# Finer-grained start-up loads and hi/lo weight splits shared between ScalarE and VectorE, a GpSimd rope wait, and a reworked final-norm tail

A Trainium2 kernel in raw Bass, reviewed for correctness before it was run.

## The reference

~~~python
import jax, jax.numpy as jnp
from jax import lax
import numpy as np
D_MODEL = 1024
BATCH = 1
SEQ = 512
DEPTH = 1
ATT_HEADS = 8
ATT_HEAD_DIM = 64
ATT_WIDTH = ATT_HEADS * ATT_HEAD_DIM
ROPE_FRACTION_DIV = 4
ATT_ROPE_DIM = ATT_HEAD_DIM // ROPE_FRACTION_DIV
ROPE_THETA = 500000.0
IDX_HEADS = 4
IDX_DIM = 64
IDX_ROPE_DIM = IDX_DIM // ROPE_FRACTION_DIV
TOPK_MAX = 256
Q_BLOCK = 128
RET_HEADS = 4
RET_QK_DIM = 64
RET_V_DIM = 128
RET_QK_WIDTH = RET_HEADS * RET_QK_DIM
RET_V_WIDTH = RET_HEADS * RET_V_DIM
RET_CHUNK = 128
RET_THETA = 10000.0
MIX_WIDTH = ATT_WIDTH + RET_V_WIDTH
SPLITS = (ATT_WIDTH, ATT_WIDTH, ATT_WIDTH, ATT_WIDTH,
          IDX_HEADS * IDX_DIM, IDX_DIM, IDX_HEADS,
          RET_QK_WIDTH, RET_QK_WIDTH, RET_V_WIDTH, RET_V_WIDTH)
IN_WIDTH = 4 * ATT_WIDTH + IDX_HEADS * IDX_DIM + IDX_DIM + IDX_HEADS + 2 * RET_QK_WIDTH + 2 * RET_V_WIDTH
EPS = 1e-6
kernel_name = "hymba_dsa_retention_gated_layer"
def rms_norm(x, g):
    xf = x.astype(jnp.float32)
    y = xf * lax.rsqrt(jnp.mean(xf * xf, axis=-1, keepdims=True) + EPS)
    return (y * g.astype(jnp.float32)).astype(x.dtype)
def rotary(x, pos, rot_dim, theta):
    half = rot_dim // 2
    inv = 1.0 / (theta ** (jnp.arange(half, dtype=jnp.float32) / half))
    ang = pos.astype(jnp.float32)[:, None] * inv[None, :]
    cos = jnp.cos(ang)[:, None, :]
    sin = jnp.sin(ang)[:, None, :]
    xr = x[..., :rot_dim].astype(jnp.float32)
    x1, x2 = xr[..., :half], xr[..., half:]
    rot = jnp.concatenate([x1 * cos - x2 * sin, x2 * cos + x1 * sin], axis=-1).astype(x.dtype)
    return jnp.concatenate([rot, x[..., rot_dim:]], axis=-1)
def dsa_attention(q, k, v, q_idx, k_idx, w_idx, topk):
    B, S, H, hd = q.shape
    n_blocks = S // Q_BLOCK
    s_pos = jnp.arange(S)
    k_idx_f = k_idx.astype(jnp.float32)
    def block(i):
        start = i * Q_BLOCK
        qb = lax.dynamic_slice_in_dim(q, start, Q_BLOCK, axis=1)
        qib = lax.dynamic_slice_in_dim(q_idx, start, Q_BLOCK, axis=1)
        wb = lax.dynamic_slice_in_dim(w_idx, start, Q_BLOCK, axis=1)
        t = start + jnp.arange(Q_BLOCK)
        logits = jnp.einsum('bqhd,bsd->bqhs', qib.astype(jnp.float32), k_idx_f) * (IDX_DIM ** -0.5)
        score = jnp.einsum('bqh,bqhs->bqs', wb.astype(jnp.float32) * (IDX_HEADS ** -0.5),
                           jax.nn.relu(logits))
        causal = s_pos[None, :] <= t[:, None]
        score = jnp.where(causal[None], score, -jnp.inf)
        _, sel = lax.top_k(score, topk)
        valid = sel <= t[None, :, None]
        kg = jax.vmap(lambda kb, ib: kb[ib])(k, sel)
        vg = jax.vmap(lambda vb, ib: vb[ib])(v, sel)
        att = jnp.einsum('bqhd,bqkhd->bhqk', qb.astype(jnp.float32),
                         kg.astype(jnp.float32)) * (hd ** -0.5)
        att = jnp.where(valid[:, None], att, -jnp.inf)
        p = jax.nn.softmax(att, axis=-1)
        out = jnp.einsum('bhqk,bqkhd->bqhd', p, vg.astype(jnp.float32))
        return out.astype(q.dtype)
    outs = lax.map(block, jnp.arange(n_blocks))
    return outs.transpose(1, 0, 2, 3, 4).reshape(B, S, H, hd)
def retention(q, k, v):
    B, S, H, dk = q.shape
    dv = v.shape[-1]
    C = RET_CHUNK
    N = S // C
    gamma = 1.0 - 2.0 ** (-5.0 - jnp.arange(H, dtype=jnp.float32))
    log_g = jnp.log(gamma)
    qf = q.astype(jnp.float32).reshape(B, N, C, H, dk)
    kf = (k.astype(jnp.float32) * (dk ** -0.5)).reshape(B, N, C, H, dk)
    vf = v.astype(jnp.float32).reshape(B, N, C, H, dv)
    idx = jnp.arange(C, dtype=jnp.float32)
    diff = idx[:, None] - idx[None, :]
    decay = jnp.where(diff[None] >= 0,
                      jnp.exp(log_g[:, None, None] * jnp.maximum(diff, 0.0)[None]), 0.0)
    scores = jnp.einsum('bnihd,bnjhd->bnhij', qf, kf) * decay[None, None]
    inner = jnp.einsum('bnhij,bnjhe->bnihe', scores, vf)
    zeta = jnp.exp(log_g[:, None] * (C - 1.0 - idx)[None, :])
    kv = jnp.einsum('bnjhd,hj,bnjhe->bnhde', kf, zeta, vf)
    g_chunk = jnp.exp(log_g * C)[None, :, None, None]
    def step(state, kv_n):
        return state * g_chunk + kv_n, state
    _, r_prev = lax.scan(step, jnp.zeros((B, H, dk, dv), jnp.float32), kv.transpose(1, 0, 2, 3, 4))
    r_prev = r_prev.transpose(1, 0, 2, 3, 4)
    xi = jnp.exp(log_g[:, None] * (idx + 1.0)[None, :])
    cross = jnp.einsum('bnihd,hi,bnhde->bnihe', qf, xi, r_prev)
    out = (inner + cross).reshape(B, S, H, dv)
    out = out * lax.rsqrt(jnp.mean(out * out, axis=-1, keepdims=True) + EPS)
    return out.astype(q.dtype)
def setup_inputs(seed: int = 0) -> dict:
    key = jax.random.key(seed)
    kx, kg, kin, kout, kf = jax.random.split(key, 5)
    x = jax.random.normal(kx, (BATCH, SEQ, D_MODEL), jnp.float32)
    norm_gain = 1.0 + 0.02 * jax.random.normal(kg, (DEPTH, D_MODEL), jnp.float32)
    w_in = jax.random.normal(kin, (DEPTH, D_MODEL, IN_WIDTH), jnp.float32) * (D_MODEL ** -0.5)
    w_out = jax.random.normal(kout, (DEPTH, MIX_WIDTH, D_MODEL), jnp.float32) * (MIX_WIDTH ** -0.5)
    final_gain = 1.0 + 0.02 * jax.random.normal(kf, (D_MODEL,), jnp.float32)
    return {"x": x, "norm_gain": norm_gain, "w_in": w_in, "w_out": w_out, "final_gain": final_gain}
def reference(x, norm_gain, w_in, w_out, final_gain):
    B, S, _ = x.shape
    pos = jnp.arange(S)
    topk = min(TOPK_MAX, S // 4)
    split_points = np.cumsum(SPLITS)[:-1].tolist()
    h = x
    for layer in range(DEPTH):
        u = rms_norm(h, norm_gain[layer])
        z = jnp.einsum('bsd,de->bse', u, w_in[layer])
        (q_a, k_a, v_a, g_a, q_i, k_i, w_i, q_r, k_r, v_r, g_r) = jnp.split(z, split_points, axis=-1)
        q_a = rotary(q_a.reshape(B, S, ATT_HEADS, ATT_HEAD_DIM), pos, ATT_ROPE_DIM, ROPE_THETA)
        k_a = rotary(k_a.reshape(B, S, ATT_HEADS, ATT_HEAD_DIM), pos, ATT_ROPE_DIM, ROPE_THETA)
        v_a = v_a.reshape(B, S, ATT_HEADS, ATT_HEAD_DIM)
        q_i = rotary(q_i.reshape(B, S, IDX_HEADS, IDX_DIM), pos, IDX_ROPE_DIM, ROPE_THETA)
        k_i = rotary(k_i.reshape(B, S, 1, IDX_DIM), pos, IDX_ROPE_DIM, ROPE_THETA)[:, :, 0, :]
        y_a = dsa_attention(q_a, k_a, v_a, q_i, k_i, w_i, topk).reshape(B, S, ATT_WIDTH)
        y_a = y_a * jax.nn.silu(g_a)
        q_r = rotary(q_r.reshape(B, S, RET_HEADS, RET_QK_DIM), pos, RET_QK_DIM, RET_THETA)
        k_r = rotary(k_r.reshape(B, S, RET_HEADS, RET_QK_DIM), pos, RET_QK_DIM, RET_THETA)
        v_r = v_r.reshape(B, S, RET_HEADS, RET_V_DIM)
        y_r = retention(q_r, k_r, v_r).reshape(B, S, RET_V_WIDTH)
        y_r = y_r * jax.nn.silu(g_r)
        mix = jnp.concatenate([y_a, y_r], axis=-1)
        h = h + jnp.einsum('bse,ed->bsd', mix, w_out[layer])
    return rms_norm(h, final_gain)
_drawn_inputs = setup_inputs
def setup_inputs(seed=0):
    import zlib
    import numpy as np
    out = dict(_drawn_inputs(seed))
    spreads = {}
    factors = {'norm_gain': 2.987, 'final_gain': 2.874}
    for name, (base, spread) in spreads.items():
        noise = np.random.default_rng([zlib.crc32(name.encode()), seed]).standard_normal(out[name].shape)
        drawn = base * np.exp(spread * noise) if base else spread * noise
        out[name] = __import__('jax').numpy.asarray(drawn.astype(out[name].dtype))
    for name, factor in factors.items():
        out[name] = (out[name] * factor).astype(out[name].dtype)
    return out
~~~

## The kernel before

This version passed the check below.

Parts that the change does not touch are left out, as marked.

~~~python
from contextlib import ExitStack
import numpy as np
import concourse.bass as bass
from concourse import mybir
F32 = mybir.dt.float32
F32R = mybir.dt.float32r
ALU = mybir.AluOpType
ACT = mybir.ActivationFunctionType
P = 128
SEQ, D_MODEL = 512, 1024
MT = SEQ // P
KT = D_MODEL // P
HEADS, HD = 8, 64
ATT_W = HEADS * HD
IDX_HEADS, IDX_DIM = 4, 64
ROPE_HALF = HD // 4 // 2
ROPE_THETA = 500000.0
TOPK = min(256, SEQ // 4)
RH, RQK, RV = 4, 64, 128
RET_THETA = 10000.0
RET_HALF = RQK // 2
EPS = 1e-6
MASKED = -1e30
TAKEN = -3e38
NEVER = -2e38
IDX_W = IDX_HEADS * IDX_DIM + IDX_DIM + IDX_HEADS
BASE = 4 * ATT_W
CHUNKS = [("idx", BASE, IDX_W), ("q", 0, ATT_W), ("k", ATT_W, ATT_W), ("v", 2 * ATT_W, ATT_W),
# ... lines 29 to 32 left out
NCH = len(CHUNKS)
CW = 512
OUT_CH = D_MODEL // CW
KH = KT // 2
KQ = 2
QS = KT // KQ
UNITS = QS * (NCH + OUT_CH)
RAW, RING = 3, 6
GROUPS = NCH * MT
OUT_PIECES = [(m, n * CW, CW) for n in range(OUT_CH) for m in range(MT)]
OUT_PIECES[-1:] = [(MT - 1, D_MODEL - CW + w, CW // 2) for w in (0, CW // 2)]
OUT_GROUPS = len(OUT_PIECES)
LEFT = 5 * P
C_V, C_RQK, C_RV, C_RG, C_AG = 3, 4, 5, 6, 7
ATT0 = MT * C_RQK
PAIRS = HEADS // 2
STEPS = MT * PAIRS
RET0 = MT * C_RG
TOPK0 = 6
ROUNDS = TOPK // 8
WARM_UP = 9
TAB_WIDTHS = [("att_cos", MT * ROPE_HALF), ("att_sin", MT * 2 * ROPE_HALF),
              ("ret_cos", MT * RET_HALF), ("ret_sin", MT * 2 * RET_HALF), ("decay", RH * P),
              ("xi", 2 * P), ("zeta", RH), ("g_chunk", 2), ("causal", P)]
TAB, TAB_W = {}, 0
for name, width in TAB_WIDTHS:
    TAB[name] = (TAB_W, TAB_W + width)
    TAB_W += width
TAB_EARLY = TAB["att_sin"][1]
IDX_ROW = 6 * IDX_DIM + IDX_HEADS
NORM = KT
FIRST_ROW = SEQ + IDX_W
def tables():
    t = np.zeros((P, TAB_W), np.float32)
# ... lines 67 to 126 left out
def hymba_layer(nc, x, w_in, w_out, final_gain, table, first, out):
    with ExitStack() as ctx:
        def sb(name, shape, dt=F32):
            return ctx.enter_context(nc.sbuf_tensor(name, shape, dt))
        def sem(name):
            return ctx.enter_context(nc.semaphore(name))
# ... lines 133 to 140 left out
        with nc.sbuf_tensor("k_stack", [P, HEADS, SEQ], F32R) as k_stack:
# ... lines 142 to 145 left out
        with nc.sbuf_tensor("idx_z", [P, MT, IDX_ROW], F32) as idx_z:
# ... lines 147 to 149 left out
        with nc.sbuf_tensor("idx_stack", [P, IDX_HEADS + 2, SEQ], F32R) as idx_stack:
# ... lines 151 to 184 left out
        ret_ms, ret_r, rcoef = small[:, 56:60], small[:, 60:64], small[:, 64:68]
        out_ms, out_ms1, out_rstd = small[:, 92:92 + OUT_GROUPS], small[:, 76:80], small[:, 80:84]
        minus_half, ms_eps = small[:, 84:88], small[:, 88:92]
        x_again = retT[:, 0:4, :]
        fgain = retT[:, 4:6, :].rearrange("p a c -> p (a c)")
        bank = [ctx.enter_context(nc.psum_tensor(f"bank{i}", [P, 512], F32)) for i in range(8)]
        proj_ps, score_ps, trans_ps, att_ps, mid_ps = bank[0:2], bank[2:4], bank[4:6], bank[6], bank[7]
        idx_ps = bank[2:6]
        def sems(names):
            return [sem(n) for n in names.split()]
        tab_early_in, tab_in, fgain_in, left_stored, right_stored = sems(
            "tab_early_in tab_in fgain_in left_stored right_stored")
        first0_in, first1_in = sems("first0_in first1_in")
        rows_in = [sem(f"rows_in{m}") for m in range(MT)]
        first_unit_in = [None] + [sem(f"first_unit_in{u}") for u in range(1, QS)]
        raw_in = [sem(f"raw_in{i}") for i in range(RAW)]
        again_in = [sem(f"again_in{i}") for i in range(4)]
        warm_up_zero, ident_zero, ident_done, warmed, minus_half_done = sems(
            "warm_up_zero ident_zero ident_done warmed minus_half_done")
        xhi_done, xlo_done, whi_first, wlo_first = sems("xhi_done xlo_done whi_first wlo_first")
        sq_even, sq_odd, rstd_done, hrstd_done = sems("sq_even sq_odd rstd_done hrstd_done")
        whi_done, wlo_done, w_used, proj_done, z_done, z_scaled = sems(
            "whi_done wlo_done w_used proj_done z_done z_scaled")
        rope_step, rope_done, t_done, t_evac, qx_done = sems("rope_step rope_done t_done t_evac qx_done")
        idx_lo_done, idx_mm, relu_done, score_step, round_step, mask_done = sems(
            "idx_lo_done idx_mm relu_done score_step round_step mask_done")
        klo_done, q_hi_done, q_rest_done, q_lo_done, qk_done, max_done, negmax_done, exp_done = sems(
            "klo_done q_hi_done q_rest_done q_lo_done qk_done max_done negmax_done exp_done")
        pt_done, pt_evac, pv_done, att_step, y_att_psum, att_mixed = sems(
            "pt_done pt_evac pv_done att_step y_att_psum att_mixed")
        tanh_done, rgate_done, agate_psum = sems("tanh_done rgate_done agate_psum")
        q_pad_zeroed, q_padded = sems("q_pad_zeroed q_padded")
        state_zeroed, st_mm, st_evac, kv_mm, state_step = sems("state_zeroed st_mm st_evac kv_mm state_step")
        ret_mm, ret_sq, ret_step, y_ret_psum, ret_mixed = sems("ret_mm ret_sq ret_step y_ret_psum ret_mixed")
        mixT_mm, mixhi_done, mixlo_done = sems("mixT_mm mixhi_done mixlo_done")
        h_part, h_added, h_gained, h_sq, h_step, left_ready, right_ready = sems(
            "h_part h_added h_gained h_sq h_step left_ready right_ready")
        def T(name):
            lo, hi = TAB[name]
            return tab[:, lo:hi]
        def z_bank(g):
            return bank[g] if g < MT else proj_ps[g % 2]
        def idx_t_ps(m):
            return bank[(4, 5, 6, 3)[m]]
        def ring_slot(u):
            return (u - QS) % RAW, (u - QS) // RAW + 1
        def raw_unit(u):
            w = unit_source(u, w_in, w_out)[1]
            if u < QS:
                lo = (NORM if KQ * u < KH else 0) + KQ * u % KH * FIRST_ROW
                both = first_in[KQ * u // KH][:, lo:lo + KQ * FIRST_ROW]
                return both.rearrange("p (k c) -> p k c", k=KQ)[:, :, SEQ:]
            return w_raw[:, ring_slot(u)[0], :].rearrange("p (k c) -> p k c", k=KQ)[:, :, 0:w]
        def split_unit(t, u):
            w = unit_source(u, w_in, w_out)[1]
            return t[:, u % RING, :].rearrange("p (k c) -> p k c", k=KQ)[:, :, 0:w]
        block = ctx.enter_context(nc.Block())
        def cols(b):
            return (b + 1) * P
        @block.sync
        def _(sp):
            def load_unit(u):
                if u >= QS + RAW:
                    sp.wait_ge(wlo_done, u - RAW + 1)
                sp.dma_start(raw_unit(u), unit_source(u, w_in, w_out)[0]).then_inc(raw_in[ring_slot(u)[0]], 16)
            def load_rows(m):
                sp.dma_start(x_rows[m], x[0, m * P:(m + 1) * P, :]).then_inc(rows_in[m], 16)
            cut = NORM + FIRST_ROW
            sp.dma_start(first_in[0][:, 0:cut], first[:, 0:cut]).then_inc(first0_in, 16)
            sp.dma_start(first_k[1], first[:, cut:cut + FIRST_ROW]).then_inc(first1_in, 16)
            for u in range(1, QS):
                lo = KQ * u % KH * FIRST_ROW + (NORM if KQ * u < KH else 0)
                a = NORM + KQ * u * FIRST_ROW
                sp.dma_start(first_in[KQ * u // KH][:, lo:lo + KQ * FIRST_ROW],
                             first[:, a:a + KQ * FIRST_ROW]).then_inc(first_unit_in[u], 16)
            load_unit(QS)
            load_unit(QS + 1)
            load_rows(0)
            load_rows(1)
            load_rows(3)
            load_unit(QS + 2)
            sp.dma_start(tab[:, 0:TAB_EARLY], table[:, 0:TAB_EARLY]).then_inc(tab_early_in, 16)
            load_unit(QS + 3)
            load_rows(2)
            sp.dma_start(tab[:, TAB_EARLY:], table[:, TAB_EARLY:]).then_inc(tab_in, 16)
            for u in range(2 * QS, UNITS):
                load_unit(u)
            sp.wait_ge(ret_mm, MT)
            sp.dma_start(x_again[:, 0, :], x[0, 0:P, 0:CW]).then_inc(again_in[0], 16)
            sp.dma_start(fgain, final_gain.rearrange("(a d) -> a d", a=1).broadcast_to([P, D_MODEL])).then_inc(fgain_in, 16)
            for i in range(1, OUT_CH * MT):
                n, m = i // MT, i % MT
                if i >= 4:
                    sp.wait_ge(h_gained, i - 3)
                    sp.wait_ge(h_sq, i - 3)
                sp.dma_start(x_again[:, i % 4, :], x[0, m * P:(m + 1) * P, n * CW:(n + 1) * CW]).then_inc(again_in[i % 4], 16)
            for m in range(MT):
                sp.wait_ge(left_ready, m + 1)
                sp.dma_start(out[0, m * P:(m + 1) * P, 0:LEFT], h_out[:, m, 0:LEFT]).then_inc(left_stored, 16)
            sp.wait_ge(left_stored, 16 * MT)
            sp.wait_ge(right_stored, 16 * MT)
        @block.tensor
        def _(pe):
            pe.wait_ge(warm_up_zero, 1)
            for i in range(WARM_UP):
                pe.matmul(proj_ps[0][:, 0:P], th[:, 0:P], th[:, 0:P], start=True, stop=True)
            def first_products(u, kk):
                k = KQ * u + kk
                pe.wait_ge(xhi_done, k + 1)
                if k == 0:
                    pe.wait_ge(whi_first, 1)
                else:
                    pe.wait_ge(whi_done, u + 1)
                for m in range(MT):
                    pe.matmul(z_bank(m)[:, 0:IDX_W], xT_hi[:, k, m * P:(m + 1) * P], split_unit(w_hi, u)[:, kk, :],
                              start=k == 0, stop=False)
                pe.wait_ge(xlo_done, k + 1)
                if k == 0:
                    pe.wait_ge(wlo_first, 1)
                else:
                    pe.wait_ge(wlo_done, u + 1)
                for m in range(MT):
                    o, t = z_bank(m)[:, 0:IDX_W], slice(m * P, (m + 1) * P)
                    pe.matmul(o, xT_hi[:, k, t], split_unit(w_lo, u)[:, kk, :], start=False, stop=False)
                    mm = pe.matmul(o, xT_lo[:, k, t], split_unit(w_hi, u)[:, kk, :], start=False, stop=False)
                return mm
            def last_products(u, m):
                o, t = z_bank(m)[:, 0:IDX_W], slice(m * P, (m + 1) * P)
                for kk in range(KQ):
                    k = KQ * u + kk
                    pe.matmul(o, xT_hi[:, k, t], split_unit(w_hi, u)[:, kk, :], start=False, stop=False)
                    pe.matmul(o, xT_hi[:, k, t], split_unit(w_lo, u)[:, kk, :], start=False, stop=False)
                    mm = pe.matmul(o, xT_lo[:, k, t], split_unit(w_hi, u)[:, kk, :], start=False, stop=k == KT - 1)
                mm.then_inc(proj_done, 1)
            def proj(g, q):
# ... lines 320 to 325 left out
                if q == 0:
# ... lines 327 to 334 left out
                    elif g >= GROUPS + 2:
                        pe.wait_ge(h_added, g - 2 - GROUPS + 1)
                    if g >= GROUPS:
                        pe.wait_ge(mixlo_done, 2 * (m + 1))
                pe.wait_ge(wlo_done, u + 1)
                o = proj_ps[g % 2][:, 0:w]
                hi = w_hi[:, u % RING, :].rearrange("p (k c) -> p k c", k=KQ)
# ... lines 342 to 407 left out
            def scores(s):
                b, p = s // PAIRS, s % PAIRS
                pe.wait_ge(klo_done, MT)
                pe.wait_ge(q_lo_done, b + 1)
                pe.wait_ge(q_rest_done, b + 1)
                for hh in range(2):
# ... lines 414 to 462 left out
            pe.wait_ge(xlo_done, KT)
            pe.wait_ge(wlo_done, QS)
            for m in range(MT):
                last_products(QS - 1, m)
# ... lines 467 to 500 left out
        def _(act):
            def split_hi(u):
                if u >= QS:
                    act.wait_ge(raw_in[ring_slot(u)[0]], 16 * ring_slot(u)[1])
                if u >= RING:
# ... lines 506 to 508 left out
                    else:
                        act.wait_ge(w_used, (QS - 1) * c + q + 1)
                act.activation(split_unit(w_hi, u), raw_unit(u), ACT.Copy).then_inc(whi_done, 1)
            def x_hi(k):
                act.activation(xT_hi[:, k, :], xT_raw[k], ACT.Copy, scale=gain[:, k:k + 1]).then_inc(xhi_done, 1)
            def square_x(m):
                act.wait_ge(rows_in[m], 16)
                if m:
                    act.wait_ge(sq_even, 1)
                act.activation(squares[0], x_rows[m], ACT.Square, scale=D_MODEL ** -0.5,
                               accum_out=ssq[:, m:m + 1]).then_inc(sq_even, 1)
            act.wait_ge(ident_done, 1)
            act.activation(junk[:, 0:1], ident[:, 0:1], ACT.Exp).then_inc(warmed, 1)
            act.wait_ge(first0_in, 16)
            x_hi(0)
            act.activation(split_unit(w_hi, 0)[:, 0, :], raw_unit(0)[:, 0, :], ACT.Copy).then_inc(whi_first, 1)
            act.wait_ge(first1_in, 16)
            x_hi(1)
            act.activation(split_unit(w_hi, 0)[:, 1, :], raw_unit(0)[:, 1, :], ACT.Copy).then_inc(whi_done, 1)
            for u in range(1, QS):
                act.wait_ge(first_unit_in[u], 16)
                x_hi(KQ * u)
                x_hi(KQ * u + 1)
                split_hi(u)
            def project_out(g):
                c, m = g // MT, g % MT
                act.wait_ge(proj_done, g + 1)
                if c == 0:
                    k0, k1 = 4 * IDX_DIM, 5 * IDX_DIM
                    act.activation(idx_z[:, m, 0:k1], z_bank(g)[:, 0:k1], ACT.Copy)
                    act.activation(idx_z[:, m, k1:IDX_ROW], z_bank(g)[:, k0:IDX_W], ACT.Copy).then_inc(z_done, 1)
                    return
                if c == 1 and m % 2 == 0:
# ... lines 542 to 545 left out
                if i is not None:
                    if i >= MT + 2:
                        act.wait_ge(t_done, i - 1)
                    act.activation(zt[:, g % 2, :], src[:, :], ACT.Copy, scale=scale).then_inc(z_done, 1)
                elif c in (C_V, C_RV):
                    dst = (v_att if c == C_V else v_ret)[:, m, :]
                    act.activation(dst, src[:, :], ACT.Copy, scale=scale).then_inc(z_done, 1)
                else:
                    i = g - MT * C_RG
# ... lines 555 to 558 left out
                    else:
                        act.wait_ge(rope_done, 4 * MT)
                    act.activation(th[:, :], src[:, :], ACT.Tanh, scale=half_rstd[:, m:m + 1]).then_inc(tanh_done, 1)
            def transposed_out(g):
                i = transposed(g)
# ... lines 564 to 568 left out
                if c == 0:
                    ps = idx_t_ps(m)
                    for hh in range(2):
                        act.activation(idx_q[0:64, hh::2, t], ps[64 * hh:64 * hh + 64, 0:2 * P].rearrange(
                            "p (a t) -> p a t", a=2), ACT.Copy)
                    act.activation(idx_kh[:, t], ps[:, 2 * P:3 * P], ACT.Copy).then_inc(t_evac, 1)
                    return
                if c == 2:
# ... lines 577 to 584 left out
                dst = {1: qT, C_RQK: retT[:, 0:4, :]}[c][:, :, t]
                act.activation(dst, src, ACT.Copy).then_inc(t_evac, 1)
            def relus(b):
                for h in range(IDX_HEADS):
# ... lines 589 to 603 left out
            def exps(s):
# ... lines 605 to 608 left out
                for hh in range(2):
                    pr = prob[:, hh, 0:cols(b)]
                    act.activation(pr, pr, ACT.Exp, bias=neg_max[:, hh:hh + 1], scale=HD ** -0.5,
                                   accum_out=den[:, b % 2, 2 * p + hh:2 * p + hh + 1]).then_inc(exp_done, 1)
            def probT_out(s):
                b = s // PAIRS
                for hh in range(2):
# ... lines 616 to 618 left out
                    elif hh == 0:
                        act.wait_ge(score_step, 5 * (MT - 1))
                    act.activation(probT[:, hh, 0:cols(b)], trans_ps[hh][:, 0:cols(b)], ACT.Copy).then_inc(pt_evac, 1)
            def ret_squares(n):
                act.wait_ge(ret_mm, n + 1)
                if n == 0:
                    act.wait_ge(warmed, 1)
                for h in range(RH):
# ... lines 627 to 629 left out
                    act.activation(junk[:, h * RV:(h + 1) * RV], mid_ps[:, h * RV:(h + 1) * RV], ACT.Square, scale=RV ** -0.5,
                                   accum_out=ret_ms[:, h:h + 1]).then_inc(ret_sq, 1)
            def mix_hi(m):
                act.wait_ge(proj_done, GROUPS - MT + m + 1)
                for half in range(2):
                    act.wait_ge(mixT_mm, 2 * m + half + 1)
                    act.activation(xT_hi[:, KH * half:KH * (half + 1), m * P:(m + 1) * P],
                                   trans_ps[half][:, :].rearrange("p (k t) -> p k t", k=KH), ACT.Copy).then_inc(mixhi_done, 1)
            split_hi(QS)
            split_hi(QS + 1)
# ... lines 640 to 647 left out
            for g in range(MT, GROUPS + OUT_GROUPS):
# ... lines 649 to 671 left out
                if next_block is not None:
                    block_q_rest(next_block)
                if RET0 <= g < RET0 + 2 * MT and (g - RET0) % 2 == 1:
                    ret_squares((g - RET0) // 2)
                if g >= GROUPS:
                    i = g - GROUPS
                    act.wait_ge(h_added, i + 1)
                    if i:
                        act.wait_ge(h_sq, i)
                    else:
                        act.wait_ge(ret_sq, RH * MT)
                    m, c0, w = OUT_PIECES[i]
                    complete = c0 + w == D_MODEL
                    tile, c0 = c0 // CW * MT + m, c0 % CW
                    act.activation(junk[:, 0:w], x_again[:, tile % 4, c0:c0 + w], ACT.Square,
                                   scale=D_MODEL ** -0.5, accum_out=out_ms[:, i:i + 1]).then_inc(h_sq, 1)
                    if complete:
                        right = h_out[:, m, LEFT:D_MODEL]
                        act.wait_ge(h_gained, i + 1)
                        act.wait_ge(h_step, 2 * m + 2)
                        act.activation(right, right, ACT.Copy, scale=out_rstd[:, m:m + 1]).then_inc(right_ready, 1)
                        act.wait_ge(right_ready, m + 1)
                        act.dma_start(out[0, m * P:(m + 1) * P, LEFT:D_MODEL], right).then_inc(right_stored, 16)
        @block.gpsimd
        def _(pool):
            step = 0
            def xi_times_q(m):
                t = slice(m * P, (m + 1) * P)
                pool.wait_ge(t_evac, 3 * MT + m + 1)
                pool.tensor_tensor(qxT[:, :, t], qrT[:, :, t], T("xi").rearrange("p (a t) -> p a t", a=2),
                                   ALU.mult).then_inc(qx_done, 1)
            def chain(ins):
                nonlocal step
                step += 1
                ins.then_inc(rope_step, 1)
                return step
            def rsqrt(out, ms, eps_at, done, count, more=None):
                n = ms.shape[1]
                if more is None:
                    pool.tensor_scalar(eps_at, ms, EPS, None, ALU.add).then_inc(done, 1)
                else:
                    pool.tensor_scalar(eps_at, ms, more, EPS, ALU.add, ALU.add).then_inc(done, 1)
                pool.wait_ge(done, count + 1)
                pool.tensor_tensor(out, eps_at, minus_half[:, 0:n], ALU.pow).then_inc(done, 1)
                pool.wait_ge(done, count + 2)
            pool.memset(ident, 0.0).then_inc(ident_zero, 1)
# ... lines 718 to 720 left out
            pool.memset(q_pad[:, :, :, :], 0.0).then_inc(q_pad_zeroed, 1)
            pool.memset(minus_half, -0.5).then_inc(minus_half_done, 1)
            pool.wait_ge(minus_half_done, 1)
            def x_rstd(pair):
# ... lines 725 to 727 left out
                rsqrt(rstd[:, c], ssq[:, c], ms_eps[:, c], rstd_done, 2 * pair)
                pool.tensor_scalar(half_rstd[:, c], rstd[:, c], 0.5, None, ALU.mult).then_inc(hrstd_done, 1)
            x_rstd(0)
            for pair in range(2):
# ... lines 732 to 747 left out
                pool.wait_ge(rope_step, last)
                pool.tensor_tensor(z[:, :, :, 0:2 * ROPE_HALF], ta, tb, ALU.add).then_inc(rope_done, 2)
            for g in range(MT, GROUPS):
                i = transposed(g)
# ... lines 752 to 759 left out
                ta = rope_a[:, 0:heads * 2 * half].rearrange("p (h s e) -> p h s e", h=heads, s=2)
                tb = rope_b[:, 0:heads * 2 * half].rearrange("p (h s e) -> p h s e", h=heads, s=2)
                cos = T("ret_cos" if ret else "att_cos")[:, m * half:(m + 1) * half]
                sin = T("ret_sin" if ret else "att_sin")[:, 2 * m * half:2 * (m + 1) * half]
                cos = cos.rearrange("p (h e) -> p h e", h=1).broadcast_to([P, heads, half])
                sin = sin.rearrange("p (h s e) -> p h s e", h=1, s=2)
                if ret:
                    pool.wait_ge(tab_in, 16)
                zg = g + 1
                pool.wait_ge(z_done, zg)
                pool.wait_ge(rope_done, i)
                for s in range(2):
                    chain(pool.tensor_tensor(ta[:, :, s, :], z[:, :, s, :], cos, ALU.mult))
                    last = chain(pool.tensor_tensor(tb[:, :, s, :], z[:, :, 1 - s, :],
                                                    sin[:, :, s, :].broadcast_to([P, heads, half]), ALU.mult))
                pool.wait_ge(rope_step, last)
                add = pool.tensor_tensor(z, ta, tb, ALU.add)
                if c in (1, 2):
                    add.then_inc(rope_done, 1)
                    continue
                last = chain(add)
                pool.wait_ge(rope_step, last)
                pool.tensor_tensor(kz[:, m, :].rearrange("p (h d) -> p h d", h=RH), z4[:, RH:2 * RH, :],
                                   T("zeta").rearrange("p (h d) -> p h d", d=1).broadcast_to([P, RH, RQK]),
                                   ALU.mult).then_inc(rope_done, 1)
                if m:
                    xi_times_q(m - 1)
# ... lines 787 to 802 left out
            for n in range(MT):
                if n < MT - 1:
                    pad_q(n + 1)
                pool.wait_ge(ret_sq, RH * (n + 1))
                rsqrt(ret_r, ret_ms, ms_eps, ret_step, 3 * n)
                if n:
                    pool.wait_ge(y_ret_psum, n)
                pool.tensor_scalar(rcoef, ret_r, half_rstd[:, n:n + 1], None, ALU.mult).then_inc(ret_step, 1)
                pool.wait_ge(ret_step, 3 * n + 3)
            for m in range(MT):
                pool.wait_ge(h_sq, MT + m + 1)
                left, right = out_ms[:, m:m + 1], out_ms[:, MT + m:MT + m + 1]
                if m == MT - 1:
                    pool.tensor_tensor(right, right, left, ALU.add).then_inc(h_part, 1)
                    pool.wait_ge(h_part, 1)
                    left = out_ms[:, OUT_GROUPS - 1:OUT_GROUPS]
                    pool.wait_ge(h_sq, OUT_GROUPS)
                rsqrt(out_rstd[:, m:m + 1], left, out_ms1[:, m:m + 1], h_step, 2 * m, right)
        @block.vector
        def _(dve):
            def split_lo(u):
                dve.wait_ge(whi_done, u + 1)
                dve.tensor_tensor(split_unit(w_lo, u), raw_unit(u), split_unit(w_hi, u).bitcast(F32),
                                  ALU.subtract).then_inc(wlo_done, 1)
            dve.memset(th[:, 0:P], 0.0).then_inc(warm_up_zero, 1)
            def x_lo(k):
                dve.wait_ge(xhi_done, k + 1)
                dve.scalar_tensor_tensor(out=xT_lo[:, k, :], in0=xT_raw[k], scalar=gain[:, k:k + 1],
                                         in1=xT_hi[:, k, :].bitcast(F32), op0=ALU.mult,
                                         op1=ALU.subtract).then_inc(xlo_done, 1)
            def square_x(m):
                dve.wait_ge(rows_in[m], 16)
                if m > 1:
                    dve.wait_ge(sq_odd, 1)
                dve.tensor_tensor_reduce(out=squares[1], in0=x_rows[m], in1=x_rows[m], scale=1.0 / D_MODEL,
                                         scalar=0.0, op0=ALU.mult, op1=ALU.add, accum_out=ssq[:, m:m + 1]).then_inc(sq_odd, 1)
            def scale_z(m):
                dve.wait_ge(z_done, m + 1)
                dve.wait_ge(hrstd_done, m // 2 + 1)
                dve.tensor_scalar(idx_z[:, m, :], idx_z[:, m, :], rstd[:, m:m + 1], None, ALU.mult).then_inc(z_scaled, 1)
            def first_lo(kk):
                dve.tensor_tensor(split_unit(w_lo, 0)[:, kk, :], raw_unit(0)[:, kk, :],
                                  split_unit(w_hi, 0)[:, kk, :].bitcast(F32), ALU.subtract).then_inc(wlo_done if kk else wlo_first, 1)
            x_lo(0)
            dve.wait_ge(whi_first, 1)
            first_lo(0)
            x_lo(1)
            dve.wait_ge(whi_done, 1)
            first_lo(1)
            for u in range(1, QS):
                x_lo(KQ * u)
                x_lo(KQ * u + 1)
                split_lo(u)
            split_lo(QS)
            split_lo(QS + 1)
            square_x(1)
            square_x(3)
            split_lo(QS + 2)
            scale_z(0)
            scale_z(1)
            split_lo(QS + 3)
            scale_z(2)
            scale_z(3)
            def index_lo(m):
# ... lines 867 to 871 left out
                dve.tensor_tensor(idx_kl[:, t], ps[:, 2 * P:3 * P], idx_kh[:, t].bitcast(F32),
                                  ALU.subtract).then_inc(idx_lo_done, 1)
            def key_lo(m):
                t = slice(m * P, (m + 1) * P)
# ... lines 876 to 880 left out
            def block_q_lo(b):
                dve.wait_ge(q_hi_done, b + 1)
                for hh in range(2):
                    for dst, r in ((q_hl, 64), (q_lh, 0)):
                        upper = (q_hl[0:64, 0::2, :], q_lh[64:128, 1::2, :])[hh]
                        ins = dve.tensor_tensor(dst[r:r + 64, hh::2, :], qT[64 * hh:64 * hh + 64, :, b * P:(b + 1) * P],
                                                upper.bitcast(F32), ALU.subtract)
                ins.then_inc(q_lo_done, 1)
            def index_scores(b):
                dve.wait_ge(z_scaled, b + 1)
# ... lines 891 to 902 left out
                diag = keys[b][:, b * P:(b + 1) * P]
                dve.tensor_tensor(diag, diag, T("causal"), ALU.add).then_inc(score_step, 1)
            def topk_round(r):
                b = 1 + r // ROUNDS
                dve.wait_ge(round_step, 2 * r) if r else None
                dve.wait_ge(score_step, 5 * b)
                dve.max(top8[:, :], keys[b][:, :]).then_inc(round_step, 1)
                dve.wait_ge(round_step, 2 * r + 1)
                dve.match_replace(keys[b][:, :], top8[:, :], keys[b][:, :], TAKEN).then_inc(round_step, 1)
                if r % ROUNDS == ROUNDS - 1:
                    dve.wait_ge(round_step, 2 * r + 2)
                    dve.tensor_scalar(keys[b][:, :], keys[b][:, :], NEVER, MASKED, ALU.is_gt, ALU.mult).then_inc(mask_done, 1)
            def masked_max(s):
                b = s // PAIRS
                dve.wait_ge(mask_done, b) if b else None
                if s:
                    dve.wait_ge(negmax_done, s)
                    dve.wait_ge(exp_done, 2 * s)
                for hh in range(2):
# ... lines 922 to 928 left out
                    dve.tensor_tensor_reduce(out=o, in0=score_ps[hh][:, 0:cols(b)], in1=mask, scale=1.0, scalar=TAKEN,
                                             op0=ALU.add, op1=ALU.max, accum_out=row_max[:, hh:hh + 1]).then_inc(max_done, 1)
                dve.wait_ge(max_done, 2 * s + 2)
                dve.tensor_scalar(neg_max, row_max, -(HD ** -0.5), None, ALU.mult).then_inc(negmax_done, 1)
            tmp_last_read = [None]
            def gate(g):
# ... lines 935 to 942 left out
                dve.scalar_tensor_tensor(out=dst, in0=th[:, :], scalar=1.0, in1=proj_ps[g % 2][:, :], op0=ALU.add,
                                         op1=ALU.mult).then_inc(rgate_done if ret else agate_psum, 1)
                if not straight:
                    dve.wait_ge(agate_psum, m + 1)
                    dve.wait_ge(y_att_psum, m + 1)
                    dve.tensor_tensor(mix[:, m, w], mix[:, m, w], tmp[:, :], ALU.mult).then_inc(att_mixed, 1)
                    tmp_last_read[0] = (att_mixed, m + 1)
            def attention_out(b):
# ... lines 951 to 955 left out
                dve.wait_ge(att_step, 2 * b + 1)
                dve.tensor_scalar(acoef, rden, half_rstd[:, b:b + 1], None, ALU.mult).then_inc(att_step, 1)
                dve.wait_ge(att_step, 2 * b + 2)
                co = acoef.rearrange("p (h d) -> p h d", d=1).broadcast_to([P, HEADS, HD])
                src = att_ps[:, :].rearrange("p (h d) -> p h d", h=HEADS)
                half = mix[:, b, 0:ATT_W]
                if b < MT - 1:
                    dve.tensor_tensor(half.rearrange("p (h d) -> p h d", h=HEADS), src, co, ALU.mult).then_inc(y_att_psum, 1)
                else:
                    dve.wait_ge(*tmp_last_read[0])
                    dve.tensor_tensor(tmp[:, :].rearrange("p (h d) -> p h d", h=HEADS), src, co, ALU.mult).then_inc(y_att_psum, 1)
                    dve.wait_ge(y_att_psum, b + 1)
                    dve.wait_ge(agate_psum, MT)
                    dve.tensor_tensor(half, half, tmp[:, :], ALU.mult).then_inc(att_mixed, 1)
                    tmp_last_read[0] = (att_mixed, MT)
            def decayed(n):
                dve.wait_ge(st_mm, n + 1)
                if n:
                    dve.wait_ge(ret_mm, n)
                dve.tensor_tensor(st_sb[:, :], mid_ps[:, :], T("decay"), ALU.mult).then_inc(st_evac, 1)
            def next_state(n):
                dve.wait_ge(kv_mm, n + 1)
# ... lines 978 to 994 left out
            def retention_out(n):
# ... lines 996 to 998 left out
                dve.tensor_tensor(tmp[:, :].rearrange("p (h d) -> p h d", h=RH),
                                  mid_ps[:, :].rearrange("p (h d) -> p h d", h=RH),
                                  rcoef.rearrange("p (h d) -> p h d", d=1).broadcast_to([P, RH, RV]),
                                  ALU.mult).then_inc(y_ret_psum, 1)
                dve.wait_ge(y_ret_psum, n + 1)
                dve.wait_ge(rgate_done, n + 1)
                half = mix[:, n, ATT_W:2 * ATT_W]
                dve.tensor_tensor(half, half, tmp[:, :], ALU.mult).then_inc(ret_mixed, 1)
                tmp_last_read[0] = (ret_mixed, n + 1)
            def mix_lo(m):
                for half in range(2):
                    dve.wait_ge(mixhi_done, 2 * m + half + 1)
                    ks, t = slice(KH * half, KH * (half + 1)), slice(m * P, (m + 1) * P)
                    dve.tensor_tensor(xT_lo[:, ks, t], trans_ps[half][:, :].rearrange("p (k t) -> p k t", k=KH),
                                      xT_hi[:, ks, t].bitcast(F32), ALU.subtract).then_inc(mixlo_done, 1)
            def add_residual(i):
                m, c0, width = OUT_PIECES[i]
                w, tile, c0 = slice(c0, c0 + width), c0 // CW * MT + m, c0 % CW
                h = x_again[:, tile % 4, c0:c0 + width]
                dve.wait_ge(proj_done, GROUPS + i + 1)
                dve.wait_ge(again_in[tile % 4], 16 * (tile // 4 + 1))
                dve.tensor_tensor(h, proj_ps[i % 2][:, 0:width], h, ALU.add).then_inc(h_added, 1)
                dve.wait_ge(h_added, i + 1)
                dve.wait_ge(fgain_in, 16)
                if i == 0:
                    dve.wait_ge(qk_done, 2 * STEPS)
                dve.tensor_tensor(h_out[:, m, w], h, fgain[:, w], ALU.mult).then_inc(h_gained, 1)
            def normalise(m, i):
                dve.wait_ge(h_gained, i + 1)
                dve.wait_ge(h_step, 2 * m + 2)
                w = slice(0, LEFT)
                dve.tensor_scalar(h_out[:, m, w], h_out[:, m, w], out_rstd[:, m:m + 1], None, ALU.mult).then_inc(left_ready, 1)
            for g in range(MT, GROUPS + OUT_GROUPS):
                for u in splits_at(g):
                    split_lo(u)
                if g == MT + 1:
                    for m in range(MT):
                        index_lo(m)
                if 0 <= g - 2 - 2 * MT < MT:
# ... lines 1038 to 1065 left out
_INS = ["x", "w_in", "w_out", "final_gain"]
def kernel(**inputs):
# ... lines 1068 to 1073 left out
    args = [nc.dram_tensor(f"in_{n}", a.shape, mybir.dt.from_np(a.dtype), kind="ExternalInput").ap()
            for n, a in arrays.items()]
    out = nc.dram_tensor("out", (1, SEQ, D_MODEL), F32, kind="ExternalOutput").ap()
# ... lines 1077 to 1080 left out
~~~

## The change

The change shortens both ends of the kernel. At the start, the first four contraction rows arrive in separate DMAs and are split row by row. VectorE makes the first high weight half while ScalarE makes the first high half of `x`, so TensorE can begin sooner. At the end, VectorE squares and reduces the last output piece, seeded with the partial mean square plus EPS, so that GpSimd needs only one power after it. One extra wait holds back the second half of GpSimd's last rotary step until VectorE has finished the low query half of block 1.

~~~diff
--- before.py
+++ after.py
@@ -50,8 +50,9 @@
 RET0 = MT * C_RG
 TOPK0 = 6
 ROUNDS = TOPK // 8
 WARM_UP = 9
+BY_K = 2
 TAB_WIDTHS = [("att_cos", MT * ROPE_HALF), ("att_sin", MT * 2 * ROPE_HALF),
               ("ret_cos", MT * RET_HALF), ("ret_sin", MT * 2 * RET_HALF), ("decay", RH * P),
               ("xi", 2 * P), ("zeta", RH), ("g_chunk", 2), ("causal", P)]
 TAB, TAB_W = {}, 0
@@ -193,11 +194,11 @@
         def sems(names):
             return [sem(n) for n in names.split()]
         tab_early_in, tab_in, fgain_in, left_stored, right_stored = sems(
             "tab_early_in tab_in fgain_in left_stored right_stored")
-        first0_in, first1_in = sems("first0_in first1_in")
+        first_in_k = [sem(f"first_in_k{k}") for k in range(KQ * BY_K)]
         rows_in = [sem(f"rows_in{m}") for m in range(MT)]
-        first_unit_in = [None] + [sem(f"first_unit_in{u}") for u in range(1, QS)]
+        first_unit_in = [None] * BY_K + [sem(f"first_unit_in{u}") for u in range(BY_K, QS)]
         raw_in = [sem(f"raw_in{i}") for i in range(RAW)]
         again_in = [sem(f"again_in{i}") for i in range(4)]
         warm_up_zero, ident_zero, ident_done, warmed, minus_half_done = sems(
             "warm_up_zero ident_zero ident_done warmed minus_half_done")
@@ -216,10 +217,10 @@
         q_pad_zeroed, q_padded = sems("q_pad_zeroed q_padded")
         state_zeroed, st_mm, st_evac, kv_mm, state_step = sems("state_zeroed st_mm st_evac kv_mm state_step")
         ret_mm, ret_sq, ret_step, y_ret_psum, ret_mixed = sems("ret_mm ret_sq ret_step y_ret_psum ret_mixed")
         mixT_mm, mixhi_done, mixlo_done = sems("mixT_mm mixhi_done mixlo_done")
-        h_part, h_added, h_gained, h_sq, h_step, left_ready, right_ready = sems(
-            "h_part h_added h_gained h_sq h_step left_ready right_ready")
+        h_part, h_added, h_gained, h_sq, h_step, left_ready, right_ready, h_sq_last = sems(
+            "h_part h_added h_gained h_sq h_step left_ready right_ready h_sq_last")
         def T(name):
             lo, hi = TAB[name]
             return tab[:, lo:hi]
         def z_bank(g):
@@ -249,11 +250,12 @@
                 sp.dma_start(raw_unit(u), unit_source(u, w_in, w_out)[0]).then_inc(raw_in[ring_slot(u)[0]], 16)
             def load_rows(m):
                 sp.dma_start(x_rows[m], x[0, m * P:(m + 1) * P, :]).then_inc(rows_in[m], 16)
             cut = NORM + FIRST_ROW
-            sp.dma_start(first_in[0][:, 0:cut], first[:, 0:cut]).then_inc(first0_in, 16)
-            sp.dma_start(first_k[1], first[:, cut:cut + FIRST_ROW]).then_inc(first1_in, 16)
-            for u in range(1, QS):
+            sp.dma_start(first_in[0][:, 0:cut], first[:, 0:cut]).then_inc(first_in_k[0], 16)
+            for k in range(1, KQ * BY_K):
+                sp.dma_start(first_k[k], first[:, NORM + k * FIRST_ROW:NORM + (k + 1) * FIRST_ROW]).then_inc(first_in_k[k], 16)
+            for u in range(BY_K, QS):
                 lo = KQ * u % KH * FIRST_ROW + (NORM if KQ * u < KH else 0)
                 a = NORM + KQ * u * FIRST_ROW
                 sp.dma_start(first_in[KQ * u // KH][:, lo:lo + KQ * FIRST_ROW],
                              first[:, a:a + KQ * FIRST_ROW]).then_inc(first_unit_in[u], 16)
@@ -290,18 +292,18 @@
                 pe.matmul(proj_ps[0][:, 0:P], th[:, 0:P], th[:, 0:P], start=True, stop=True)
             def first_products(u, kk):
                 k = KQ * u + kk
                 pe.wait_ge(xhi_done, k + 1)
-                if k == 0:
-                    pe.wait_ge(whi_first, 1)
+                if u < BY_K and kk == 0:
+                    pe.wait_ge(whi_first, u + 1)
                 else:
                     pe.wait_ge(whi_done, u + 1)
                 for m in range(MT):
                     pe.matmul(z_bank(m)[:, 0:IDX_W], xT_hi[:, k, m * P:(m + 1) * P], split_unit(w_hi, u)[:, kk, :],
                               start=k == 0, stop=False)
                 pe.wait_ge(xlo_done, k + 1)
-                if k == 0:
-                    pe.wait_ge(wlo_first, 1)
+                if u < BY_K and kk == 0:
+                    pe.wait_ge(wlo_first, u + 1)
                 else:
                     pe.wait_ge(wlo_done, u + 1)
                 for m in range(MT):
                     o, t = z_bank(m)[:, 0:IDX_W], slice(m * P, (m + 1) * P)
@@ -518,15 +520,17 @@
                 act.activation(squares[0], x_rows[m], ACT.Square, scale=D_MODEL ** -0.5,
                                accum_out=ssq[:, m:m + 1]).then_inc(sq_even, 1)
             act.wait_ge(ident_done, 1)
             act.activation(junk[:, 0:1], ident[:, 0:1], ACT.Exp).then_inc(warmed, 1)
-            act.wait_ge(first0_in, 16)
+            def first_hi(u, kk):
+                act.activation(split_unit(w_hi, u)[:, kk, :], raw_unit(u)[:, kk, :], ACT.Copy).then_inc(whi_done if kk else whi_first, 1)
+            act.wait_ge(first_in_k[0], 16)
             x_hi(0)
-            act.activation(split_unit(w_hi, 0)[:, 0, :], raw_unit(0)[:, 0, :], ACT.Copy).then_inc(whi_first, 1)
-            act.wait_ge(first1_in, 16)
-            x_hi(1)
-            act.activation(split_unit(w_hi, 0)[:, 1, :], raw_unit(0)[:, 1, :], ACT.Copy).then_inc(whi_done, 1)
-            for u in range(1, QS):
+            for k in range(1, KQ * BY_K):
+                act.wait_ge(first_in_k[k], 16)
+                x_hi(k)
+                first_hi(k // KQ, k % KQ)
+            for u in range(BY_K, QS):
                 act.wait_ge(first_unit_in[u], 16)
                 x_hi(KQ * u)
                 x_hi(KQ * u + 1)
                 split_hi(u)
@@ -682,10 +686,11 @@
                         act.wait_ge(ret_sq, RH * MT)
                     m, c0, w = OUT_PIECES[i]
                     complete = c0 + w == D_MODEL
                     tile, c0 = c0 // CW * MT + m, c0 % CW
-                    act.activation(junk[:, 0:w], x_again[:, tile % 4, c0:c0 + w], ACT.Square,
-                                   scale=D_MODEL ** -0.5, accum_out=out_ms[:, i:i + 1]).then_inc(h_sq, 1)
+                    if i < OUT_GROUPS - 1:
+                        act.activation(junk[:, 0:w], x_again[:, tile % 4, c0:c0 + w], ACT.Square,
+                                       scale=D_MODEL ** -0.5, accum_out=out_ms[:, i:i + 1]).then_inc(h_sq, 1)
                     if complete:
                         right = h_out[:, m, LEFT:D_MODEL]
                         act.wait_ge(h_gained, i + 1)
                         act.wait_ge(h_step, 2 * m + 2)
@@ -768,8 +773,10 @@
                 zg = g + 1
                 pool.wait_ge(z_done, zg)
                 pool.wait_ge(rope_done, i)
                 for s in range(2):
+                    if i == 4 * MT - 1 and s:
+                        pool.wait_ge(q_lo_done, 2)
                     chain(pool.tensor_tensor(ta[:, :, s, :], z[:, :, s, :], cos, ALU.mult))
                     last = chain(pool.tensor_tensor(tb[:, :, s, :], z[:, :, 1 - s, :],
                                                     sin[:, :, s, :].broadcast_to([P, heads, half]), ALU.mult))
                 pool.wait_ge(rope_step, last)
@@ -811,14 +818,15 @@
                 pool.wait_ge(ret_step, 3 * n + 3)
             for m in range(MT):
                 pool.wait_ge(h_sq, MT + m + 1)
                 left, right = out_ms[:, m:m + 1], out_ms[:, MT + m:MT + m + 1]
-                if m == MT - 1:
-                    pool.tensor_tensor(right, right, left, ALU.add).then_inc(h_part, 1)
-                    pool.wait_ge(h_part, 1)
-                    left = out_ms[:, OUT_GROUPS - 1:OUT_GROUPS]
-                    pool.wait_ge(h_sq, OUT_GROUPS)
-                rsqrt(out_rstd[:, m:m + 1], left, out_ms1[:, m:m + 1], h_step, 2 * m, right)
+                if m < MT - 1:
+                    rsqrt(out_rstd[:, m:m + 1], left, out_ms1[:, m:m + 1], h_step, 2 * m, right)
+                    continue
+                pool.tensor_scalar(out_ms1[:, m:m + 1], left, right, EPS, ALU.add, ALU.add).then_inc(h_part, 1)
+                pool.wait_ge(h_sq_last, 1)
+                pool.tensor_tensor(out_rstd[:, m:m + 1], out_ms[:, OUT_GROUPS - 1:OUT_GROUPS], minus_half[:, 0:1],
+                                   ALU.pow).then_inc(h_step, 2)
         @block.vector
         def _(dve):
             def split_lo(u):
                 dve.wait_ge(whi_done, u + 1)
@@ -839,18 +847,21 @@
             def scale_z(m):
                 dve.wait_ge(z_done, m + 1)
                 dve.wait_ge(hrstd_done, m // 2 + 1)
                 dve.tensor_scalar(idx_z[:, m, :], idx_z[:, m, :], rstd[:, m:m + 1], None, ALU.mult).then_inc(z_scaled, 1)
-            def first_lo(kk):
-                dve.tensor_tensor(split_unit(w_lo, 0)[:, kk, :], raw_unit(0)[:, kk, :],
-                                  split_unit(w_hi, 0)[:, kk, :].bitcast(F32), ALU.subtract).then_inc(wlo_done if kk else wlo_first, 1)
-            x_lo(0)
-            dve.wait_ge(whi_first, 1)
-            first_lo(0)
-            x_lo(1)
-            dve.wait_ge(whi_done, 1)
-            first_lo(1)
-            for u in range(1, QS):
+            def first_lo(u, kk):
+                if kk:
+                    dve.wait_ge(whi_done, u + 1)
+                else:
+                    dve.wait_ge(whi_first, u + 1)
+                dve.tensor_tensor(split_unit(w_lo, u)[:, kk, :], raw_unit(u)[:, kk, :],
+                                  split_unit(w_hi, u)[:, kk, :].bitcast(F32), ALU.subtract).then_inc(wlo_done if kk else wlo_first, 1)
+            dve.wait_ge(first_in_k[0], 16)
+            dve.tensor_copy(split_unit(w_hi, 0)[:, 0, :], raw_unit(0)[:, 0, :]).then_inc(whi_first, 1)
+            for k in range(KQ * BY_K):
+                x_lo(k)
+                first_lo(k // KQ, k % KQ)
+            for u in range(BY_K, QS):
                 x_lo(KQ * u)
                 x_lo(KQ * u + 1)
                 split_lo(u)
             split_lo(QS)
@@ -1021,8 +1032,13 @@
                 dve.wait_ge(h_added, i + 1)
                 dve.wait_ge(fgain_in, 16)
                 if i == 0:
                     dve.wait_ge(qk_done, 2 * STEPS)
+                if i == OUT_GROUPS - 1:
+                    dve.wait_ge(h_part, 1)
+                    dve.tensor_tensor_reduce(out=st_sb[:, 0:width], in0=h, in1=h, scale=1.0 / D_MODEL,
+                                             scalar=out_ms1[:, m:m + 1], op0=ALU.mult, op1=ALU.add,
+                                             accum_out=out_ms[:, i:i + 1]).then_inc(h_sq_last, 1)
                 dve.tensor_tensor(h_out[:, m, w], h, fgain[:, w], ALU.mult).then_inc(h_gained, 1)
             def normalise(m, i):
                 dve.wait_ge(h_gained, i + 1)
                 dve.wait_ge(h_step, 2 * m + 2)
~~~

## The check

The check is the build for the chip, then a run in the instruction-level simulator with its race detector on. The run must end, and the outputs must be finite and agree with the reference within bounds. The ways it can end:

A. it passes
B. a data race: two accesses to the same memory (SBUF, PSUM or DRAM) that nothing orders, a PSUM bank conflict among them
C. a semaphore race: a wait that different increments can meet, or an increment or clear that is not ordered with a wait and can change what the wait sees
D. deadlock or hang: instructions wait on each other for ever, whether the build finds the cycle, the simulator stops, or the run times out
E. NaN or inf turns up in an output or on the way
F. wrong values: finite, but they differ from the reference by more than the check allows
G. a read of memory that was never written or still holds another tile's data, or an access out of bounds
H. the build refuses the kernel: no space, an operand or instruction that the hardware rules do not allow, or a check of the builder such as low-precision accumulation
I. the chip stops the program with an error

## The review, before the run

**`whi_first` (least trusted).** Before the change, ScalarE alone incremented it, once. Now two engines do.
- VectorE: `dve.tensor_copy(split_unit(w_hi, 0)[:, 0, :], ...).then_inc(whi_first, 1)`, after `first_in_k[0]`.
- ScalarE: `first_hi(1, 0)` at k = 2, through `then_inc(whi_done if kk else whi_first, 1)`.

Before its increment, ScalarE waits only on `ident_done` and `first_in_k[0..2]`. None of these comes after the VectorE copy, so the two increments are unordered.

For u = 0, TensorE waits `whi_first >= 1` and then reads `w_hi` row 0, which VectorE writes. ScalarE's increment for row 2 alone would satisfy that wait. `first_lo(0, 0)` has the same weakness: VectorE waits for 1 before it reads back its own copy. The Trainium skill's VectorE page says queue order does not make such a read-back safe, so the semaphore has to carry it.

The waits for 2 are sound, since they need both increments. In the likely timing VectorE's single copy finishes long before ScalarE has done `x_hi(0)`, `x_hi(1)`, `first_hi(0, 1)`, `x_hi(2)` and `first_hi(1, 0)`. Values should therefore be right, but no line enforces that order. Every other compute semaphore whose increments are visible has one incrementing engine. The tail even gets its own `h_sq_last` rather than letting VectorE bump `h_sq`.

**Other start-up counts.** `whi_done` gets 1 from k = 1 and 2 from k = 3, then one per unit, so `u + 1` still holds. `wlo_first` reaches 2 and `wlo_done` reaches 2, both from VectorE. The PE branch `u < BY_K and kk == 0` matches the producers.

**Loads.** KH is 4, so k = 0..3 lie in `first_in[0]`. The first DMA covers `gain` and row 0, and the next three cover one row each. Units 2 and 3 start at offsets 0 and 2·FIRST_ROW of `first_in[1]`. `first_unit_in[1]` is None and the loops start at BY_K. VectorE's direct read of row 0 is covered by its own wait on `first_in_k[0]`; later rows are ordered through ScalarE's increments.

**GpSimd rope wait.** It fires once, at i = 15 (g = 19), for `q_lo_done >= 2`. A cycle would need `block_q_lo(1)` to depend on something that GpSimd does behind this wait, such as the step that the transposes of g = 19 wait for. Attention starts at ATT0 = 16, so block 1 scores belong to about g = 20, and transposes trail their projection. A hang looks unlikely, though the scheduling lines are not shown.

**Tail counts.** OUT_GROUPS is 9. ScalarE raises `h_sq` for i = 0..7, which gives 8. GpSimd at m = 3 waits for 8, and ScalarE at i = 8 also waits for 8. `h_step` is 6 after three `rsqrt` calls and 8 after the increment of 2, which both consumers expect.

The chain is h_sq 8, `h_part`, the VectorE reduction, `h_sq_last`, the power, then `h_step` 8. ScalarE's square for i = 7 needs `h_added` 8 and `h_sq` 7, and stands behind the i = 6 step with its wait for `h_step` 6; none of these needs that chain, so there is no cycle.

**Tail data.** `out_ms1[:, 3]` is ordered by `h_part` and `out_ms[:, 8]` by `h_sq_last`. VectorE reads `h` after `h_added` 9. `st_sb` serves as scratch after TensorE's last retention read, because `proj_done` for the last group follows it in TensorE order.

**Numerics.** EPS is added once. The reduction starts from left + right + EPS and adds the sum of h²/1024, so the power gives the right rstd. A pointer `scalar` in `tensor_tensor_reduce` is new here; earlier uses pass floats. That is a small build risk. The VectorE copy to float32r should round as ScalarE's did, and `w_lo` absorbs any difference.

A 17%, B 6%, C 64%, D 5%, E 1%, F 2%, G 1%, H 3%, I 1%.

Forecast: C.

## The result

The version failed with a semaphore race.

~~~text
SemaphoreRace: Activation (I-2036) increments semaphore 129:whi_first from 1 to 2 and is not ordered after DVE (I-2820)'s wait for it >= 1, which can be met by DVE (I-2816) (incremented it to 1) and also by this update: on hardware the wait may pass after either.
~~~

## The repair

A later version passed the same check. Against the failing version:

~~~diff
--- before.py
+++ after.py
@@ -196,19 +196,21 @@
         tab_early_in, tab_in, fgain_in, left_stored, right_stored = sems(
             "tab_early_in tab_in fgain_in left_stored right_stored")
         first_in_k = [sem(f"first_in_k{k}") for k in range(KQ * BY_K)]
         rows_in = [sem(f"rows_in{m}") for m in range(MT)]
         first_unit_in = [None] * BY_K + [sem(f"first_unit_in{u}") for u in range(BY_K, QS)]
         raw_in = [sem(f"raw_in{i}") for i in range(RAW)]
         again_in = [sem(f"again_in{i}") for i in range(4)]
         warm_up_zero, ident_zero, ident_done, warmed, minus_half_done = sems(
             "warm_up_zero ident_zero ident_done warmed minus_half_done")
-        xhi_done, xlo_done, whi_first, wlo_first = sems("xhi_done xlo_done whi_first wlo_first")
+        xhi_done, xlo_done = sems("xhi_done xlo_done")
+        whi_first = [sem(f"whi_first{u}") for u in range(BY_K)]
+        wlo_first = [sem(f"wlo_first{u}") for u in range(BY_K)]
         sq_even, sq_odd, rstd_done, hrstd_done = sems("sq_even sq_odd rstd_done hrstd_done")
         whi_done, wlo_done, w_used, proj_done, z_done, z_scaled = sems(
             "whi_done wlo_done w_used proj_done z_done z_scaled")
         rope_step, rope_done, t_done, t_evac, qx_done = sems("rope_step rope_done t_done t_evac qx_done")
         idx_lo_done, idx_mm, relu_done, score_step, round_step, mask_done = sems(
             "idx_lo_done idx_mm relu_done score_step round_step mask_done")
         klo_done, q_hi_done, q_rest_done, q_lo_done, qk_done, max_done, negmax_done, exp_done = sems(
             "klo_done q_hi_done q_rest_done q_lo_done qk_done max_done negmax_done exp_done")
         pt_done, pt_evac, pv_done, att_step, y_att_psum, att_mixed = sems(
@@ -288,27 +290,27 @@
         @block.tensor
         def _(pe):
             pe.wait_ge(warm_up_zero, 1)
             for i in range(WARM_UP):
                 pe.matmul(proj_ps[0][:, 0:P], th[:, 0:P], th[:, 0:P], start=True, stop=True)
             def first_products(u, kk):
                 k = KQ * u + kk
                 pe.wait_ge(xhi_done, k + 1)
                 if u < BY_K and kk == 0:
-                    pe.wait_ge(whi_first, u + 1)
+                    pe.wait_ge(whi_first[u], 1)
                 else:
                     pe.wait_ge(whi_done, u + 1)
                 for m in range(MT):
                     pe.matmul(z_bank(m)[:, 0:IDX_W], xT_hi[:, k, m * P:(m + 1) * P], split_unit(w_hi, u)[:, kk, :],
                               start=k == 0, stop=False)
                 pe.wait_ge(xlo_done, k + 1)
                 if u < BY_K and kk == 0:
-                    pe.wait_ge(wlo_first, u + 1)
+                    pe.wait_ge(wlo_first[u], 1)
                 else:
                     pe.wait_ge(wlo_done, u + 1)
                 for m in range(MT):
                     o, t = z_bank(m)[:, 0:IDX_W], slice(m * P, (m + 1) * P)
                     pe.matmul(o, xT_hi[:, k, t], split_unit(w_lo, u)[:, kk, :], start=False, stop=False)
                     mm = pe.matmul(o, xT_lo[:, k, t], split_unit(w_hi, u)[:, kk, :], start=False, stop=False)
                 return mm
             def last_products(u, m):
                 o, t = z_bank(m)[:, 0:IDX_W], slice(m * P, (m + 1) * P)
@@ -516,19 +518,19 @@
             def square_x(m):
                 act.wait_ge(rows_in[m], 16)
                 if m:
                     act.wait_ge(sq_even, 1)
                 act.activation(squares[0], x_rows[m], ACT.Square, scale=D_MODEL ** -0.5,
                                accum_out=ssq[:, m:m + 1]).then_inc(sq_even, 1)
             act.wait_ge(ident_done, 1)
             act.activation(junk[:, 0:1], ident[:, 0:1], ACT.Exp).then_inc(warmed, 1)
             def first_hi(u, kk):
-                act.activation(split_unit(w_hi, u)[:, kk, :], raw_unit(u)[:, kk, :], ACT.Copy).then_inc(whi_done if kk else whi_first, 1)
+                act.activation(split_unit(w_hi, u)[:, kk, :], raw_unit(u)[:, kk, :], ACT.Copy).then_inc(whi_done if kk else whi_first[u], 1)
             act.wait_ge(first_in_k[0], 16)
             x_hi(0)
             for k in range(1, KQ * BY_K):
                 act.wait_ge(first_in_k[k], 16)
                 x_hi(k)
                 first_hi(k // KQ, k % KQ)
             for u in range(BY_K, QS):
                 act.wait_ge(first_unit_in[u], 16)
                 x_hi(KQ * u)
@@ -846,23 +848,23 @@
                                          scalar=0.0, op0=ALU.mult, op1=ALU.add, accum_out=ssq[:, m:m + 1]).then_inc(sq_odd, 1)
             def scale_z(m):
                 dve.wait_ge(z_done, m + 1)
                 dve.wait_ge(hrstd_done, m // 2 + 1)
                 dve.tensor_scalar(idx_z[:, m, :], idx_z[:, m, :], rstd[:, m:m + 1], None, ALU.mult).then_inc(z_scaled, 1)
             def first_lo(u, kk):
                 if kk:
                     dve.wait_ge(whi_done, u + 1)
                 else:
-                    dve.wait_ge(whi_first, u + 1)
+                    dve.wait_ge(whi_first[u], 1)
                 dve.tensor_tensor(split_unit(w_lo, u)[:, kk, :], raw_unit(u)[:, kk, :],
-                                  split_unit(w_hi, u)[:, kk, :].bitcast(F32), ALU.subtract).then_inc(wlo_done if kk else wlo_first, 1)
+                                  split_unit(w_hi, u)[:, kk, :].bitcast(F32), ALU.subtract).then_inc(wlo_done if kk else wlo_first[u], 1)
             dve.wait_ge(first_in_k[0], 16)
-            dve.tensor_copy(split_unit(w_hi, 0)[:, 0, :], raw_unit(0)[:, 0, :]).then_inc(whi_first, 1)
+            dve.tensor_copy(split_unit(w_hi, 0)[:, 0, :], raw_unit(0)[:, 0, :]).then_inc(whi_first[0], 1)
             for k in range(KQ * BY_K):
                 x_lo(k)
                 first_lo(k // KQ, k % KQ)
             for u in range(BY_K, QS):
                 x_lo(KQ * u)
                 x_lo(KQ * u + 1)
                 split_lo(u)
             split_lo(QS)
             split_lo(QS + 1)
~~~

## Why

**The fault.** `whi_first` became one counter with two unordered incrementers. The change adds an increment on VectorE:

`dve.tensor_copy(split_unit(w_hi, 0)[:, 0, :], raw_unit(0)[:, 0, :]).then_inc(whi_first, 1)`

ScalarE increments it too, through `first_hi`: `.then_inc(whi_done if kk else whi_first, 1)`. ScalarE's loop runs k = 1, 2, 3, giving `(u, kk)` = (0, 1), (1, 0), (1, 1). Only k = 2 has `kk == 0`, so ScalarE increments `whi_first` exactly once. The total is 2, one from each engine.

**How the message comes about.** I-2816, which took the count to 1 on DVE, must be the `tensor_copy`, the only DVE increment. I-2036 must be ScalarE's k = 2 step. DVE's only wait for 1 is in `first_lo(0, 0)`, `dve.wait_ge(whi_first, u + 1)`, so I-2820 belongs to that call.

Up to k = 2 ScalarE's visible waits are `ident_done` and `first_in_k[0]` to `first_in_k[2]`. The last three count DMA completions, and the tool found no path from DVE's wait to ScalarE's increment. Either increment could therefore be the first to arrive. A wait for 1 then does not say which row of `w_hi` is ready: row 0, written by VectorE, or row 2, written by ScalarE.

In the simulated run VectorE came first, as "from 1 to 2" for ScalarE shows. The check objects to the missing order, not to a value seen in that run.

TensorE's wait in `first_products(0, 0)` has the same weakness, and matmuls reading row 0 follow it. The message names only the DVE wait, so whether the checker would report TensorE's next is not settled. The waits for 2 need both increments and are not ambiguous.

In the version before, `whi_first` had one increment, from ScalarE, and every wait asked for 1. Moving the first row to VectorE, while row 2 (before, covered by unit 1's single increment of `whi_done`) began to use the same counter from ScalarE, removed that property.

**The repair.** `whi_first = [sem(f"whi_first{u}") for u in range(BY_K)]` makes two semaphores. The `tensor_copy` increments `whi_first[0]`; ScalarE's k = 2 step increments `whi_first[1]`. The waits become `pe.wait_ge(whi_first[u], 1)` and `dve.wait_ge(whi_first[u], 1)`.

Each wait can now be met by one instruction only, the one that writes the row read next. That is a cure, because the wait now proves what its reader needs. For the high half of row 2 a wait on `whi_first[1]`, without `whi_first[0]`, is enough, since ScalarE writes that row; row 3 of unit 1 still has its wait on `whi_done`.

**What has nothing to do with it.** Both increments of the old `wlo_first` come from VectorE, in program order. The tool did not report it, and splitting it looks like symmetry rather than a need; splitting `whi_first` alone was not run.

The per-row loads, the GpSimd wait on `q_lo_done` and the reworked tail, with its pointer `scalar` in `tensor_tensor_reduce`, are untouched by the repair. They are in the version that passed.

## On a chip

It could in principle do harm: if ScalarE's increment for row 2 arrived before VectorE's copy of row 0, TensorE could multiply by a row of `w_hi` not yet written, giving wrong sums. That is unlikely, because ScalarE must first wait for two more DMAs and run several activations, while the copy needs only `first_in_k[0]`. This rests on the code and on the Trainium skill's architecture overview, by which engines run in parallel and synchronise only through semaphores; nothing was run on a chip.

## The review in hindsight

The forecast was right, and the review put the fault first. The deciding step was listing who increments `whi_first`, finding the `tensor_copy` on VectorE and `first_hi(1, 0)` on ScalarE, and then reading ScalarE's earlier waits to see that none follows the copy. It also told the waits for 1, which are ambiguous, from the waits for 2, which are not, and it named the `first_lo(0, 0)` wait that the tool reports.

One argument left out a detail. For VectorE's read-back it said that queue order is not enough, "so the semaphore has to carry it". The same page reports that in the cases measured one intervening VectorE operation removed the stale read, and `x_lo(0)` stands between the copy and `first_lo(0, 0)`. That is a measurement and not a guarantee, and the page adds that AWS's compiler treats such a read as needing a semaphore, so asking for one was right. The serious reader on a chip is TensorE, on another engine, which the review also named.

The doubts it left open, about the rope wait and the pointer `scalar`, proved harmless in the version that passed.

## What to carry to other kernels

When a change moves a producer of a semaphore to another engine or adds one there, list every instruction that increments that semaphore and ask which of them can be the first to arrive. A wait below the total does not prove a particular write if other increments can reach that count without it, so check what orders them; the completions of several DMAs issued by one engine, for example, are not ordered by their issue. Where two engines produce the pieces, give each piece its own semaphore, as the repair does. A likely order in time does not satisfy the race detector.
